# A change to a kernel

A Trainium2 kernel in Tile. Each change is traced through the code before it is run; then its result is given, and at the end why.

## The inputs

From the reference program:

~~~python
D_MODEL = 1024
BATCH = 1
SEQ = 256
DEPTH = 2
CTX_LEN = 256
GRID_W = 64
M_WIDTH = D_MODEL // 2
M_HEAD_DIM = 128
M_HEADS = M_WIDTH // M_HEAD_DIM
N_WIDTH = D_MODEL - M_WIDTH
N_HEAD_DIM = 64
N_HEADS = N_WIDTH // N_HEAD_DIM
MIX_WIDTH = M_WIDTH + N_WIDTH
G_COLS = 4 * M_HEADS
Q_COLS = 2 * M_WIDTH + N_WIDTH
KV_COLS = 2 * M_WIDTH + G_COLS + 2 * N_WIDTH
N_IN = Q_COLS + KV_COLS
CONV_WIDTH = 3
CHUNK = 128
WIN_H = 8
WIN_W = 16
ROPE_AXIS_DIM = M_HEAD_DIM // 2
ROPE_BASE = 10000.0
N_EXPERTS = 16
N_GROUPS = 4
EXPERTS_PER_GROUP = N_EXPERTS // N_GROUPS
TOP_K = 2
MOE_D_FF = 512
NORM_EPS = 1e-6
F_BIAS_LO = 3.0
F_BIAS_HI = 6.0
kernel_name = "hybrid_mlstm_natten_grouped_moe_dit"
_drawn_inputs = setup_inputs
def setup_inputs(seed: int = 0) -> dict:
    key = jax.random.key(seed)
    ks = jax.random.split(key, 24)
    f32 = jnp.float32
    def nrm(k, shape, s):
        return jax.random.normal(k, shape, f32) * s
    gate_base = jnp.concatenate([jnp.zeros((M_HEADS,), f32), jnp.linspace(F_BIAS_LO, F_BIAS_HI, M_HEADS),
                                 jnp.zeros((M_HEADS,), f32), jnp.linspace(F_BIAS_LO, F_BIAS_HI, M_HEADS)])
    return {
        "x": nrm(ks[0], (BATCH, SEQ, D_MODEL), 1.0),
        "c": nrm(ks[1], (BATCH, D_MODEL), 1.0),
        "ctx": nrm(ks[2], (BATCH, CTX_LEN, D_MODEL), 1.0),
        "c_ctx": nrm(ks[3], (D_MODEL,), 1.0),
        "ada_w": nrm(ks[4], (DEPTH, D_MODEL, 6 * D_MODEL), 0.5 * D_MODEL ** -0.5),
        "ada_b": nrm(ks[5], (DEPTH, 6 * D_MODEL), 0.02),
        "norm1_w": 1.0 + nrm(ks[6], (DEPTH, D_MODEL), 0.02),
        "w_in": nrm(ks[7], (DEPTH, D_MODEL, N_IN), D_MODEL ** -0.5),
        "conv_w": nrm(ks[8], (DEPTH, CONV_WIDTH, 2 * M_WIDTH), CONV_WIDTH ** -0.5),
        "conv_b": nrm(ks[9], (DEPTH, 2 * M_WIDTH), 0.02),
        "gate_b": gate_base[None, :] + nrm(ks[10], (DEPTH, G_COLS), 0.1),
        "mnorm_w": 1.0 + nrm(ks[11], (DEPTH, M_WIDTH), 0.02),
        "rpb": nrm(ks[12], (DEPTH, N_HEADS, 2 * WIN_H - 1, 2 * WIN_W - 1), 0.1),
        "w_out": nrm(ks[13], (DEPTH, MIX_WIDTH, D_MODEL), MIX_WIDTH ** -0.5),
        "norm2_w": 1.0 + nrm(ks[14], (DEPTH, D_MODEL), 0.02),
        "router_w": nrm(ks[15], (D_MODEL, N_EXPERTS), D_MODEL ** -0.5),
        "router_b": nrm(ks[16], (N_EXPERTS,), 0.01),
        "exp_w1": nrm(ks[17], (DEPTH, N_EXPERTS, D_MODEL, MOE_D_FF), D_MODEL ** -0.5),
        "exp_w3": nrm(ks[18], (DEPTH, N_EXPERTS, D_MODEL, MOE_D_FF), D_MODEL ** -0.5),
        "exp_w2": nrm(ks[19], (DEPTH, N_EXPERTS, MOE_D_FF, D_MODEL), MOE_D_FF ** -0.5),
        "final_norm_w": 1.0 + nrm(ks[20], (D_MODEL,), 0.02),
    }
def setup_inputs(seed=0):
    import zlib
    import numpy as np
    out = dict(_drawn_inputs(seed))
    spreads = {}
    factors = {'norm1_w': 8.0, 'conv_b': 44.52, 'mnorm_w': 5.593, 'rpb': 8.0, 'final_norm_w': 8.817}
    for name, (base, spread) in spreads.items():
        noise = np.random.default_rng([zlib.crc32(name.encode()), seed]).standard_normal(out[name].shape)
        drawn = base * np.exp(spread * noise) if base else spread * noise
        out[name] = jnp.asarray(drawn.astype(out[name].dtype))
    for name, factor in factors.items():
        out[name] = (out[name] * factor).astype(out[name].dtype)
    return out
~~~

## The kernel

This version passes the check below. Parts that the changes do not touch are left out, as marked.

~~~python
import itertools
from contextlib import ExitStack
import numpy as np
import concourse.bass as bass
import concourse.tile as tile
from concourse import mybir
from concourse.bass import ds
F32 = mybir.dt.float32
F32R = mybir.dt.float32r
BF = mybir.dt.bfloat16
I32 = mybir.dt.int32
AF = mybir.ActivationFunctionType
ALU = mybir.AluOpType
AX = mybir.AxisListType
PSUM = bass.MemoryType.PSUM
DRAM = bass.MemoryType.DRAM
P = 128
D = 1024
KT = D // P
# ... lines 20 to 24 left out
NE = 16
FF = 512
EPS = 1e-6
NEG = -1e30
BIG = 1 << 20
T2, T4 = 8, 3
# ... lines 31 to 36 stand in the diff
ORDER = ((0, 1, 2, 3), (1, 0, 3, 2))
KSCALE = 128.0 ** -0.5
def bcast(ap, shape):
    return ap.to_broadcast(shape)
def weave(main, fill, per):
    due = 0.0
    for i, _ in enumerate(main):
        due += per(i) if callable(per) else per
        while due >= 1:
            due -= 1
            if next(fill, None) is None:
# ... lines 48 to 50 left out
def chain(*gens):
    for g in gens:
        for _ in g:
            yield True
def alternate(a, b):
    gens = [a, b]
    while gens:
        g = gens.pop(0)
        if next(g, None):
            gens.append(g)
            yield True
# ... lines 62 to 64 left out
class Stream:
# ... lines 66 to 72 left out
    def next(self, ahead=None):
        ahead = self.ahead if ahead is None else ahead
# ... lines 75 to 82 left out
class Kernel:
# ... lines 84 to 88 left out
    def constants(self):
# ... lines 90 to 97 left out
        self.ident = p.tile([P, P], F32, name="ident")
        nc.vector.tensor_scalar(self.ident, jp, 0.0, None, op0=ALU.is_equal)
# ... lines 100 to 120 left out
        slots = self.work.tile([P, 512], F32, name="slots_f", tag="t2", bufs=T2)[:, :P]
        nc.gpsimd.iota(slots, pattern=[[1, P]], base=0, channel_multiplier=0,
                       allow_small_or_imprecise_dtypes=True)
        self.slots = p.tile([P, P], F32, name="slots")
# ... lines 125 to 128 left out
        self.rank16 = p.tile([P, 16], F32, name="rank16")
        nc.gpsimd.iota(self.rank16, pattern=[[-1, 16]], base=16, channel_multiplier=0,
                       allow_small_or_imprecise_dtypes=True)
# ... lines 132 to 144 left out
    def load(self, src, queue=None, n=512):
        pool = self.raws[self.nraw % len(self.raws)]
        self.nraw += 1
        t = pool.tile([P, 4, 512], F32, name="raw").rearrange("p a b -> p (a b)")
        (queue or self.nc.sync).dma_start(t, src)
        return t.rearrange("p (k n) -> p k n", n=n)
    def split(self, raw, k, n=2):
        pool = self.hilos[self.nhilo % len(self.hilos)]
        self.nhilo += 1
        hi = pool.tile([P, 2, 512], F32R, name="whi")
        lo = pool.tile([P, 2, 512], F32R, name="wlo")
# ... lines 156 to 158 left out
    def ps(self, dt=F32):
        return self.psum.tile([P, 512], dt, name="ps")
# ... lines 161 to 165 left out
    def ada_bias(self, l, c, n, step):
        src = self.a["ada_b"]
# ... lines 168 to 172 left out
    def ada_chunk(self, acc, raws, i, first, last):
        parts = [raw[:, k] for raw in raws for k in range(raw.shape[1])]
        for k in range(KT):
            q = k % 4
            self.nc.tensor.matmul(acc[q * 32:(q + 1) * 32], self.svec[:, k, 30 - 2 * i:62 - 2 * i], parts[k],
                                  start=first and k < 4, stop=last and k >= 4,
                                  tile_position=(0, 32 * q), skip_group_check=True)
    def ada_norm1(self, l, out, raws):
# ... lines 181 to 186 left out
        S = self.pers.tile([P, KT, 2], F32, name=f"n1S{l}")
        A = self.pers.tile([P, KT, 2], F32, name=f"n1A{l}")
# ... lines 189 to 222 left out
        ps = acc
# ... lines 224 to 228 left out
        ps = self.ps()
# ... lines 230 to 254 left out
    def norm1_T(self, r_, use, rows=None):
# ... lines 256 to 263 left out
        for k in range(0, KT, 2):
            pt = self.ps()
# ... lines 266 to 271 left out
    def norm1_mod(self, l, k, r_, src):
        nc = self.nc
        A, S = self.ada_out[l]
# ... lines 275 to 322 left out
        w = v8(self.raw.tile([P, 4, 512], F32, name="raw"))
        nc.sync.dma_start(w, self.a["w_gates"][l])
        yield True
        hi = v8(self.hilo.tile([P, 2, 512], F32R, name="whi"))
        lo = v8(self.hilo.tile([P, 2, 512], F32R, name="wlo"))
        nc.scalar.copy(hi, w)
        nc.vector.tensor_tensor(lo, w, hi.bitcast(F32), op=ALU.subtract)
        ps = self.ps()
# ... lines 331 to 337 left out
    def conv(self, l, accs, dst, ctx, k_side):
# ... lines 339 to 341 left out
        for i, ps in enumerate(accs):
            j = 4 * k_side + i
            src = ps.rearrange("p (g t) -> p g t", g=2)[:, g0:2]
# ... lines 345 to 369 left out
    def gates(self, l, got):
        nc, w, m = self.nc, self.work, self.mix
        ps = got[0]
        gb = w.tile([64, 2], F32, name="gb")
        nc.gpsimd.dma_start(gb, self.a["gate_cols"][l])
        I = w.tile([P, 512], F32, name="gI", tag="t2", bufs=T2)[:64]
# ... lines 376 to 384 left out
        R = 36
        I, Fr = I[:R], Fr[:R]
# ... lines 387 to 403 left out
        mm = m.tile([R, 8], F32, name="gm")
# ... lines 405 to 423 left out
        at = w.tile([P, 512], F32, name="gat", tag="t2", bufs=T2)[:64]
# ... lines 425 to 450 left out
        self.G = NM, WI, enm, wold
    def mlstm_head(self, h, lat_only):
# ... lines 453 to 455 left out
        tiles = (2, 3) if lat_only else (0, 1, 2, 3)
# ... lines 457 to 459 left out
        for d in range(2):
# ... lines 461 to 470 left out
            wt = w.tile([P, 4, 1], F32, name="wtok", bufs=4)
# ... lines 472 to 483 left out
        for g in range(4):
            s = slice(g * P, (g + 1) * P)
            if g in tiles:
                nc.tensor.matmul(pqk[:, s], self.kT[:, h, s], self.qT[:, h, s], start=True, stop=True,
                                 skip_group_check=True)
# ... lines 489 to 497 left out
        for d in range(2):
            dh = d * 4 + h
            pu = self.ps()
            for c in range(3):
                g = ORDER[d][c]
                nc.tensor.matmul(pu[:, c * 129:c * 129 + 129], KW[d][:, g], self.vt[:, g, h], start=True, stop=True,
                                 skip_group_check=True)
# ... lines 505 to 511 left out
        for d in range(2):
            for half in ((1,) if lat_only else (0, 1)):
                po = self.ps()
                for gi in range(2):
# ... lines 516 to 520 left out
                    if c:
                        nc.tensor.matmul(o, WB[d][:, s], CS[d][:, c - 1], start=False, stop=True,
                                         skip_group_check=True)
                o3 = po[:, :258].rearrange("p (g e) -> p g e", g=2)
                den = w.tile([P, 4], F32, name="den", bufs=4)
                row = d * 32 + h
# ... lines 527 to 530 left out
                for gi in range(2):
                    g = 2 * half + gi
                    dst = hs[:, g, h * P:(h + 1) * P]
# ... lines 534 to 539 left out
    def attention(self, l, tiles, done):
# ... lines 541 to 543 left out
        def scores(g, i):
# ... lines 545 to 548 left out
            if lat and i % 2 == 0:
                self.B = w.tile([P, 64, 4, 4], F32, name="rpbt", tag="t4", bufs=T4)
                src = self.a["rpb_rows"]
# ... lines 552 to 572 left out
                p = w.tile([P, 512], F32, name="pr", tag="t2", bufs=T2)
# ... lines 574 to 576 left out
        def turn(g, i, ps):
            nk = 4 if g >= 2 else 2
            n = nk * P
            out = []
            for j, p in enumerate(ps):
                pT = self.ps()
                for k in range(nk):
                    nc.tensor.transpose(pT[:, k * P:(k + 1) * P], p[:, k * P:(k + 1) * P], self.ident)
                t = self.att.tile([P, 512], F32, name="prT")
                (nc.vector.tensor_copy if j and i % 2 else nc.scalar.copy)(t[:, :n], pT[:, :n])
                out.append(t)
            return out
        def values(g, i, ts):
# ... lines 590 to 593 left out
            for k in range(nk):
                for j in range(2):
                    h, o = 2 * i + j, slice(64 * j, 64 * j + 64)
                    nc.tensor.matmul(pO[o, i * P:(i + 1) * P], self.nv[:, k, h * 64:(h + 1) * 64],
                                     ts[j][:, k * P:(k + 1) * P], start=k == 0, stop=k == nk - 1,
                                     tile_position=(0, 64 * j), skip_group_check=True)
# ... lines 600 to 608 left out
        ps, ts = {}, {}
# ... lines 610 to 617 left out
    def transposed(self, src, dst_hi, dst_lo, s, full=None):
        nc = self.nc
        n = src.shape[1] // P
        for kg in range(0, n, 4):
            m = min(4, n - kg)
            pt = self.ps()
# ... lines 624 to 632 left out
        tiles = (2, 3) if last else (0, 1, 2, 3)
# ... lines 634 to 731 left out
    def mixer_front(self, l, got, pg, st, tok):
# ... lines 733 to 805 left out
        rows = False
        for _ in q:
            rows = rows or next(gates) == "rows"
        for i, _ in enumerate(k):
            if i == 0:
                next(convs[0])
            for _ in range(l + 1):
                rows = rows or next(gates) == "rows"
        while not rows:
            rows = next(gates) == "rows"
# ... lines 816 to 828 left out
    def out_proj(self, l, tiles, mh, ml, pool):
        nc, w = self.nc, self.a["w_out"]
        st = Stream(self, [w[l, half, q] for half in range(2) for q in range(2)])
        def mm(acc, g, k2, part):
# ... lines 833 to 926 left out
    def norm2_cols(self, l, tiles):
        nc, m = self.nc, self.moeA
        nt = len(tiles)
# ... lines 930 to 951 left out
        A = m.tile([P, KT, 2], F32, name="A2c")
        S = m.tile([P, KT, 2], F32, name="S2c")
# ... lines 954 to 963 left out
        for k in range(KT):
            q = k % 4
            nc.tensor.matmul(cols[32 * q:32 * q + 32, 64:66], self.rw[:, k], S[:, k], start=k < 4, stop=k >= 4,
                             tile_position=(0, 32 * q), skip_group_check=True)
# ... lines 968 to 981 left out
    def norm2_turn(self, g, kg):
        nc = self.nc
        pt = self.ps()
        for j in range(4):
            k = kg * 4 + j
            nc.tensor.transpose(pt[:, j * P:(j + 1) * P], self.X[:, g, k * P:(k + 1) * P], self.ident)
        hT = self.work.tile([P, 4, P], F32, name="h2T", tag="t2", bufs=T2)
        self.turned = (nc.scalar.copy if kg else nc.vector.tensor_copy)(hT, pt.rearrange("p (k t) -> p k t", k=4))
        self.h2T[g, kg] = hT
    def norm2_logits(self, l, g, kg):
# ... lines 992 to 996 left out
        for q in range(4):
            nc.tensor.matmul(pl[32 * q:32 * q + 32, :P], self.rwA[r][:, kg * 4 + q], self.h2T[g, kg][:, q], start=kg == 0,
                             stop=kg == 1, tile_position=(0, 32 * q), skip_group_check=True)
# ... lines 1000 to 1005 left out
        self.scored = nc.tensor.matmul(pl[:, P:P + NE], part, self.selrow[:, :NE], start=True, stop=True,
                                       skip_group_check=True)
# ... lines 1008 to 1016 left out
    def norm2_rows(self, l, g, parts=True):
# ... lines 1018 to 1020 left out
        for half in range(2):
            s = slice(half * 512, (half + 1) * 512)
            nc.vector.scalar_tensor_tensor(h2[:, s], self.X[:, g, s], self.r2[:, g:g + 1], self.A2[r][:, s],
# ... lines 1024 to 1029 left out
        else:
            nc.sync.dma_start(self.hd[i * P:(i + 1) * P], h2)
    def norm2_parts(self, g):
        with self.tc.issue_after(self.chosen.ins) if g == 3 else ExitStack():
            self.nc.vector.tensor_tensor(self.h2l[:, g - 2], self.h2, self.h2h[:, g - 2].bitcast(F32), op=ALU.subtract)
# ... lines 1035 to 1043 stand in the diff
        yield from w13(0, 1)
        for e in range(NE):
            yield from w13(e + 1, 0)
            for h in range(2):
                yield w[l, e, 4 + h]
            yield from w13(e + 1, 1)
    def load_rows(self, u):
# ... lines 1051 to 1055 left out
        rows = []
        for i, n in enumerate(("whi", "wlo")):
            t = pool.tile([P, 2, 512], F32, name=n)
            self.nc.sync.dma_start(t.rearrange("p k n -> p (k n)"), u[:, i * 1024:(i + 1) * 1024])
            rows += [t[:, 0], t[:, 1]]
        return rows
    def prefetch(self, n, queue=None):
        while len(self.loaded) < n:
            u = next(self.units, None)
            if u is None:
                break
            self.loaded.append(self.load_rows(u) if self.whole else self.load(u, queue))
    def take(self, n):
        self.prefetch(n)
        u, self.loaded = self.loaded[:n], self.loaded[n:]
        return u
    def moe(self, l):
        nc, tc, a = self.nc, self.tc, self.a
        tiles = (2, 3) if l else (0, 1, 2, 3)
        nt = len(tiles)
        with tc.tile_pool(name=f"moe{l}", bufs=1, reuse_waits="tile") as m, \
                tc.tile_pool(name=f"moe2{l}", bufs=2, reuse_waits="tile") as m2, \
                tc.tile_pool(name=f"raw{l}", bufs=RAW2[l], reuse_waits="tile") as raw2, \
                ExitStack() as rest:
# ... lines 1080 to 1084 left out
            else:
                hilo2 = rest.enter_context(tc.tile_pool(name=f"hilo{l}", bufs=HILO2, reuse_waits="tile"))
# ... lines 1087 to 1090 left out
            with tc.issue_after(self.scored.ins):
# ... lines 1092 to 1095 left out
            def mod5():
                for r in ((0,) if l else (1, 0)):
                    self.mb5[r] = self.X[:, 0] if l else self.moeA.tile([P, D], F32, name="S20" if r else "S21")
# ... lines 1099 to 1103 left out
            else:
                self.experts(l, nt, R, self.hd, self.yd, mod5)
                self.raws = [self.raw]
                with tc.issue_after(self.yread.ins):
# ... lines 1108 to 1111 left out
        self.close_right()
    def route_tables(self, l, nt):
        m = self.moeA
        t = lambda name, shape, dt=F32: m.tile([P, *shape], dt, name="r_" + name)
        n = NE
# ... lines 1117 to 1123 stand in the diff
    def route_tiles(self, l, i):
        nc, V, R, n = self.nc, self.nc.vector, self.R, 2
        t = lambda name, shape: self.moeA.tile([P, n, *shape], F32, name="rt_" + name)
        w = slice(i, i + n)
        each = range(n)
        c = t("col", [8])
        mx, sm, rs, gm, k1, c0, c1 = (c[:, :, j] for j in range(7))
        sc, sel, key, low, pr, gs = t("sc", [NE]), t("sel", [NE]), t("key", [NE]), t("low", [4]), t("pr", [4, 6]), t("gs", [4])
        wide = lambda col, k: bcast(col[:, :, None], [P, n, k])
        V.tensor_reduce(mx, self.logits[:, w], axis=AX.X, op=ALU.max, negate=True)
# ... lines 1134 to 1139 left out
        p6 = pr.rearrange("p n g e -> p (n g) e")
# ... lines 1141 to 1143 left out
        V.tensor_reduce(gs, pr, axis=AX.X, op=ALU.max)
        V.tensor_reduce(gm, gs, axis=AX.X, op=ALU.max)
        for j in each:
            V.scalar_tensor_tensor(key[:, j, 0:4], gs[:, j], gm[:, j:j + 1], self.rank16[:, 0:4], op0=ALU.is_equal,
                                   op1=ALU.mult)
        V.tensor_reduce(k1, key[:, :, 0:4], axis=AX.X, op=ALU.max)
        V.tensor_tensor(low, key[:, :, 0:4], wide(k1, 4), op=ALU.is_lt)
        V.scalar_tensor_tensor(s4, bcast(low.rearrange("p n (g o) -> p (n g) o", o=1), [P, 4 * n, 4]), NEG, s4,
                               op0=ALU.mult, op1=ALU.add)
        O = R["O"]
        for k in range(2):
            V.tensor_reduce(c0, sel, axis=AX.X, op=ALU.max)
            for j in each:
                V.scalar_tensor_tensor(key[:, j], sel[:, j], c0[:, j:j + 1], self.rank16, op0=ALU.is_equal, op1=ALU.mult)
            V.tensor_reduce(c1, key, axis=AX.X, op=ALU.max)
            V.tensor_tensor(O[:, w, k], key, wide(c1, NE), op=ALU.is_equal)
# ... lines 1160 to 1162 left out
        if not l:
            for j in range(i, i + n):
                nc.scalar.mul(R["val"][:, j, :, 0], O[:, j], self.tokp[:, j:j + 1])
                nc.scalar.copy(R["val"][:, j, 1, 1], O[:, j, 1])
        G = nc.gpsimd
        both, wt = t("both", [2, NE]), t("wt", [2])
        with self.tc.issue_after(self.chosen.ins):
            for j in each:
                G.tensor_tensor(both[:, j], O[:, i + j], bcast(sc[:, j, None, :], [P, 2, NE]), op=ALU.mult)
# ... lines 1172 to 1176 left out
                    G.tensor_tensor(R["gate"][:, i + j], R["gw"][:, i + j, 0], R["gw"][:, i + j, 1], op=ALU.add)
    def route_slots(self, l, i):
        V, R, n = self.nc.vector, self.R, 2
        w = slice(i, i + n)
        pp = self.ps()[:, 0:n * NE].rearrange("p (n e) -> p n e", n=n)
        for j in range(n):
            self.earlier(i + j, pp[:, j])
        if l:
            self.routed = V.scalar_tensor_tensor(R["sg"][:, w], pp, 1.0, R["ind"][:, w], op0=ALU.add, op1=ALU.mult)
        else:
            both = self.moeA.tile([P, n, 2, NE], F32, name="rt_both2")
            for c in range(2):
                V.tensor_tensor(both[:, :, c], R["O"][:, w, c], pp, op=ALU.mult)
            V.tensor_reduce(R["slot"][:, w], both, axis=AX.X, op=ALU.add)
            for j in range(n):
                self.slotted(i + j)
    def earlier(self, i, pp):
        nc, R = self.nc, self.R
        for j in range(i + 1):
            nc.tensor.matmul(pp, self.tri if j == i else self.onesb, R["ind"][:, j], start=j == 0,
                             stop=j == i, skip_group_check=True)
    def slotted(self, i, rnd=0):
        R = self.R
        if i == 0:
            R["oh"] = self.moeA.tile([P, R["nt"], 2, P], F32R, name="r_oh")
        for c in range(2):
            self.nc.vector.tensor_scalar(R["oh"][:, i, c], self.slots, float(rnd * P), R["slot"][:, i, c:c + 1],
                                         op0=ALU.add, op1=ALU.is_equal)
    def dispatch(self, tag=""):
        nc, m, R = self.nc, self.m, self.R
        V, nt = nc.vector, R["nt"]
        pd, pw = self.ps(), self.ps()
        each = [(i, c) for i in range(nt) for c in range(2)]
        for i, c in each:
            self.routed_mm = nc.tensor.matmul(pd[:, 0:2 * NE], R["oh"][:, i, c],
                                              R["val"][:, i, c].rearrange("p f e -> p (f e)"), start=(i, c) == each[0],
                                              stop=(i, c) == each[-1], skip_group_check=True)
        z = m.tile([P, 2, NE], F32, name="dispz" + tag)
        idx = m.tile([P, 2, NE], I32, name="idx" + tag)
        d = m.tile([P, 2, NE], F32, name="disp" + tag)
        V.tensor_scalar(z[:, 0], pd[:, 0:NE], 0.0, float(BIG), op0=ALU.is_equal, op1=ALU.mult)
# ... lines 1218 to 1220 left out
        for i, c in each:
            nc.tensor.matmul(pw[:, 0:NE], R["oh"][:, i, c].bitcast(F32), R["gw"][:, i, c], start=(i, c) == each[0],
                             stop=(i, c) == each[-1], skip_group_check=True)
        V.tensor_copy(d[:, 0], pd[:, 0:NE])
        V.tensor_copy(d[:, 1], pw[:, 0:NE])
        return idx, d
    def count(self):
        R, V = self.R, self.nc.vector
        cm = self.m.tile([P, 1], F32, name="r_cm")
        pp = self.ps()[:, 0:R["n"]]
# ... lines 1231 to 1236 stand in the diff
        return self.nc.gpsimd.indirect_dma_start(out=dst, out_offset=None, in_=hd,
                                          in_offset=bass.IndirectOffsetOnAxis(ap=idx, axis=0),
                                          bounds_check=ntok - 1, oob_is_err=False)
    def scatter(self, yd, idx, ntok, src):
        s = self.nc.gpsimd.indirect_dma_start(out=yd, out_offset=bass.IndirectOffsetOnAxis(ap=idx, axis=0),
                                              in_=src, in_offset=None, bounds_check=2 * ntok - 1, oob_is_err=False)
        return s
    def expert_in(self, x, acc):
        nc = self.nc
        acc.extend((self.ps(), self.ps()))
        for h in range(2):
            w13 = self.take(2)
            for q in range(2):
                for i, ps in enumerate(acc):
                    hi, lo = self.split(w13[i], q * 2)
                    for kk in range(2):
# ... lines 1253 to 1256 left out
                        nc.tensor.matmul(ps, xh, lo[:, kk], start=False, stop=k == KT - 1)
                self.aside()
            yield True
    def expert_act(self, acc, gate, n=1):
# ... lines 1261 to 1264 left out
        for j in range(n):
            c, k = slice(j * FF // n, (j + 1) * FF // n), slice(j * 4 // n, (j + 1) * 4 // n)
            nc.scalar.activation(s[:, c], acc[0][:, c], AF.Silu)
            nc.vector.scalar_tensor_tensor(s[:, c], acc[1][:, c], gate, s[:, c], op0=ALU.mult, op1=ALU.mult)
            self.transposed(s[:, c], ah[:, k], al[:, k], slice(0, P))
        return ah, al
    def expert_out(self, aT, py, start, stop):
        nc = self.nc
        ah, al = aT
        w2 = self.take(2)
        for half in range(2):
            for k2 in range(2):
                hi, lo = self.split(w2[half], k2 * 2)
                for kk in range(2):
                    k = k2 * 2 + kk
                    nc.tensor.matmul(py[half], ah[:, k], hi[:, kk], start=start and k == 0, stop=False)
                    nc.tensor.matmul(py[half], al[:, k], hi[:, kk], start=False, stop=False)
                    nc.tensor.matmul(py[half], ah[:, k], lo[:, kk], start=False, stop=stop and k == 3)
# ... lines 1283 to 1286 left out
    def pipeline(self, x_of, gate_of, done, per, between=None):
# ... lines 1288 to 1294 left out
        for e in range(NE):
            if e + 1 < NE:
                begin(e + 1)
            aT = self.expert_act(accs[e], gate_of(e), 1 if e + 1 < NE else 2)
            if between and e + 1 == NE:
                between()
            if e % per == 0:
                py = [self.ps(), self.ps()]
# ... lines 1303 to 1307 left out
    def experts(self, l, nt, R, hd, yd, mod5):
# ... lines 1309 to 1318 left out
        held = self.routed, self.turned
# ... lines 1320 to 1353 left out
        def first(py):
            kept.append(modulated(py, XG[(NE + 1) % 3], XG[NE % 3]))
            for g in (2, 3):
                read(g)
                for s in halves:
                    y = Y[g][:, 0, s]
                    nc.gpsimd.tensor_tensor(y, y, Y[g][:, 1, s], op=ALU.add)
                    nc.vector.tensor_tensor(y, y, self.mb5[0][:, s], op=ALU.mult)
                    nc.vector.tensor_tensor(self.X[:, g, s], self.X[:, g, s], y, op=ALU.add)
            for g in (0, 1):
                read(g)
                for s in halves:
                    y = Y[g][:, 0, s]
                    nc.gpsimd.tensor_tensor(y, y, Y[g][:, 1, s], op=ALU.add)
        def modulated(py, t, y):
            for half, s in enumerate(halves):
                nc.vector.tensor_tensor(t[:, s], py[half], self.mb5[0][:, s], op=ALU.mult)
                nc.scalar.copy(y[:, s], py[half])
            return t, y
        def rows(ps, j, src, g, s):
            nc.tensor.matmul(ps, oht[:, g, j], src[:, s], start=j == 0, stop=j == 1)
            return ps
        def between():
            for g in (2, 3):
                for s in halves:
                    lat[g, s.start] = rows(self.ps(), 0, kept[0][0], g, s)
        def read(g):
            Y[g] = self.rawB.tile([P, 4, 512], F32, name="raw").rearrange("p (c h) n -> p c (h n)", c=2)
            self.yread = nc.sync.dma_start(Y[g], yd.rearrange("(c i p) d -> i p c d", c=2, p=P)[g])
        def combine(py):
            t, y = modulated(py, *(self.work.tile([P, D], F32, name=n, tag="t4", bufs=T4) for n in ("ylat", "y")))
            for g in (2, 3):
                for s in halves:
                    nc.vector.tensor_tensor(self.X[:, g, s], self.X[:, g, s], rows(lat[g, s.start], 1, t, g, s), op=ALU.add)
            self.lat_rows = [self.rstd_row(g) for g in (2, 3)]
            self.lat_done = self.squared, self.summed, self.powed
            with ExitStack() as behind:
                for i in self.lat_done:
                    behind.enter_context(tc.issue_after(i.ins))
                for g in (0, 1):
                    for s in halves:
                        z = Y[g][:, 0, s]
                        ps = rows(rows(self.ps(), 0, kept[0][1], g, s), 1, y, g, s)
                        nc.vector.tensor_tensor(z, z, ps, op=ALU.add)
                        nc.gpsimd.tensor_tensor(z, z, self.mb5[1][:, s], op=ALU.mult)
                        nc.gpsimd.tensor_tensor(self.X[:, g, s], self.X[:, g, s], z, op=ALU.add)
        with tc.issue_after(held[0].ins), tc.issue_after(held[1].ins):
            self.pipeline(x_of, lambda e: d[:, 1, e:e + 1], done, 1, between)
    def experts_blocks(self, l, nt, R, mod5):
        nc, tc, m, m2 = self.nc, self.tc, self.m, self.m2
        V, X = nc.vector, self.X
        halves = [slice(0, 512), slice(512, 1024)]
# ... lines 1406 to 1411 stand in the diff
                for j in range(nt):
                    nc.tensor.matmul(ps[:, n], src[:, j, k * P:(k + 1) * P],
                                     oh[:, j, b, es].rearrange("p e s -> p (e s)"), start=i == 0,
                                     stop=i == 2 * nt - 1, skip_group_check=True)
                    i += 1
        def group(g):
            oh = m2.tile([P, nt, 2, 4, B], F32R, name="goh")
            og = m2.tile([P, nt, 4, B], F32, name="gog")
# ... lines 1420 to 1426 stand in the diff
                ps = self.ps()
                for kk in range(2):
                    gather(ps, slice(kk * 256, kk * 256 + 256), k + kk, oh, 0, slice(0, 4))
                (nc.scalar.copy if k % 4 else V.tensor_copy)(xT[:, k:k + 2],
                                                             ps.rearrange("p (k e s) -> p k e s", k=2, e=4))
# ... lines 1432 to 1443 stand in the diff
            ps = self.ps()
            oht = m2.tile([P, 2, nt, P], F32R, name="goht")
            for pr in range(2):
                for i in range(nt):
                    j = pr * nt + i
                    nc.tensor.transpose(ps[:, j * P:(j + 1) * P], two(i, pr), self.ident)
            nc.scalar.copy(oht, ps.rearrange("p (r i t) -> p r i t", r=2, i=nt))
            G[g] = oh, og, xT, oht, gate
# ... lines 1452 to 1462 stand in the diff
            nc.scalar.activation(s[a], ps[b], AF.Silu)
            if gate is None:
                V.tensor_tensor(s[a], ps[a], s[a], op=ALU.mult)
            else:
                V.scalar_tensor_tensor(s[a], ps[a], gate[a], s[a], op0=ALU.mult, op1=ALU.mult)
            return s[a], self.ident[a, a]
        def turn(s, ident):
            pt = self.ps()
            for j in range(4):
                nc.tensor.transpose(pt[:, j * B:(j + 1) * B], s[:, j * P:(j + 1) * P], ident)
            aT = m2.tile([P, 4, B], F32, name="aT")
            nc.scalar.copy(aT, pt[:, :4 * B].rearrange("p (k s) -> p k s", k=4))
            return aT
        def outer(aT, w):
            py = self.ps()
            for k in range(4):
                pair(py, k, aT[:, k], w[4][k], w[5][k], 4)
            return py
        def rows(y, py):
            for c, s in zip((0, B), halves):
                V.tensor_tensor(y[:, s], py[c:c + B], self.mb5[0][c:c + B, s], op=ALU.mult)
        def extra(e):
            g, j = divmod(e, 4)
            oh, og = G[g][:2]
            ps = self.ps()
            for k in range(KT):
                gather(ps, slice(k * B, (k + 1) * B), k, oh, 1, slice(j, j + 1))
            x = self.work.tile([P, KT, B], F32, name="ex", tag="t2", bufs=T2)
            nc.scalar.copy(x, ps.rearrange("p (k s) -> p k s", k=KT))
            ps = self.ps()
            inner(lambda k: x[:, k], W[e], range(KT), ps)
            aT = turn(*act(ps))
            ps = self.ps()
            for i in range(nt):
                nc.tensor.transpose(ps[:B, i * P:(i + 1) * P], og[:, i, j], self.ident)
            oht = self.work.tile([P, 512], F32, name="eoht", tag="t2", bufs=T2)[:B, :nt * P]
            nc.scalar.copy(oht, ps[:B, :nt * P])
            y = self.work.tile([P, D], F32, name="y", tag="t4", bufs=T4)[:B]
            rows(y, outer(aT, W[e]))
            for i in range(nt):
                for h, s in enumerate(halves):
                    nc.tensor.matmul(acc[i][h], oht[:, i * P:(i + 1) * P], y[:, s], start=False, stop=False,
                                     skip_group_check=True)
        def combine(n, last=False):
            oht = G[n // 2][3][:, n % 2]
            for i in range(nt):
                for h, s in enumerate(halves):
                    if last:
                        nc.tensor.matmul(acc[i][h], oht[:, i].bitcast(F32), Y[n][:, s], start=False, stop=True,
                                         skip_group_check=True)
                    else:
                        for part in Y[n]:
                            nc.tensor.matmul(acc[i][h], oht[:, i], part[:, s], start=False, stop=False,
                                             skip_group_check=True)
# ... lines 1517 to 1523 left out
        def final(i, x):
            ss = self.work.tile([P, 4], F32, name="n2q", bufs=4)
            o = [self.work.tile([P, 512], F32, name="fin", tag="t2", bufs=T2) for _ in range(2)]
            for h, s in enumerate(halves):
                junk = self.work.tile([P, 512], F32, name="junk2", tag="t2", bufs=T2)
                nc.scalar.activation(junk, x[h], AF.Square, accum_out=ss[:, h:h + 1])
                V.tensor_tensor(o[h], x[h], X[:, 1, s], op=ALU.mult)
            V.tensor_scalar(ss[:, 2:3], ss[:, 0:1], 1.0 / D, EPS, op0=ALU.mult, op1=ALU.add)
            V.scalar_tensor_tensor(ss[:, 2:3], ss[:, 1:2], 1.0 / D, ss[:, 2:3], op0=ALU.mult, op1=ALU.add)
            nc.gpsimd.tensor_tensor(ss[:, 3:4], ss[:, 2:3], self.mhalf[:, 0:1], op=ALU.pow)
            nc.scalar.mul(o[0], o[0], ss[:, 3:4])
            V.tensor_scalar(o[1], o[1], ss[:, 3:4], None, op0=ALU.mult)
            for h, s in enumerate(halves):
                nc.sync.dma_start(self.out[i * P:(i + 1) * P, s], o[h])
        def first(e, ks):
# ... lines 1539 to 1571 stand in the diff
            py = outer(aT, W.pop(e))
            rows(Y[n][odd * B:odd * B + B], py)
            if odd and e + 1 < NE:
                parts(n)
            self.prefetch(len(self.raws) - 6)
            self.aside()
            if e + 1 < NE:
                first(e + 1, range(4, KT))
            self.aside()
        combine(n, True)
        for i in range(nt):
            final(i, acc[i])
        for i in range(nt):
            for h, s in enumerate(halves):
                (V.tensor_copy if h else nc.scalar.copy)(X[:, 2 + i, s], acc[i][h])
        v = nc.values_load(R["cnt"][0:1, 0:1], min_val=0, max_val=nt * P)
        with tc.If(v > P):
            self.overflow_rows(l, nt, R)
            for i in range(nt):
                final(i, [X[:, 2 + i, s] for s in halves])
    def add_mod5(self, y, g, half):
# ... lines 1593 to 1596 left out
        nc.vector.tensor_tensor(self.X[:, g, s], self.X[:, g, s], t, op=ALU.add)
    def overflow_expert(self, l, e, src, idx, ntok, gate):
# ... lines 1599 to 1601 left out
        self.gather(src, idx, ntok, xg)
        xT = self.work.tile([P, KT, P], F32, name="oxT", tag="t4", bufs=T4)
        for kg in range(2):
            pt = self.ps()
            for j in range(4):
                k = kg * 4 + j
                nc.tensor.transpose(pt[:, j * P:(j + 1) * P], xg[:, k * P:(k + 1) * P], self.ident)
            nc.vector.tensor_copy(xT[:, kg * 4:kg * 4 + 4], pt.rearrange("p (k t) -> p k t", k=4))
        hps = []
        unit = lambda u, k: a["exp_w"][l, ds(e, 1), u, :, k * 512:(k + 1) * 512].rearrange("o p f -> (o p) f")
        for n in range(2):
            ps = self.ps()
            for k in range(KT):
                wt = self.work.tile([P, 512], F32, name="ow", tag="t2", bufs=T2)
                nc.sync.dma_start(wt, unit(2 * (k // 4) + n, k % 4))
                nc.tensor.matmul(ps, xT[:, k], wt, start=k == 0, stop=k == KT - 1)
# ... lines 1618 to 1621 left out
        pt = self.ps()
        for j in range(4):
            nc.tensor.transpose(pt[:, j * P:(j + 1) * P], s[:, j * P:(j + 1) * P], self.ident)
        aT = self.work.tile([P, 4, P], F32, name="oaT", tag="t2", bufs=T2)
        nc.vector.tensor_copy(aT, pt.rearrange("p (k t) -> p k t", k=4))
        y = self.work.tile([P, D], F32, name="oy", tag="t4", bufs=T4)
        for half in range(2):
            ps = self.ps()
            for k in range(4):
                wt = self.work.tile([P, 512], F32, name="ow", tag="t2", bufs=T2)
# ... lines 1632 to 1644 left out
                f = m.tile([P, NE, 3], F32, name="of")
# ... lines 1646 to 1656 left out
    def overflow_rows(self, l, nt, R):
        nc, tc, m, m2 = self.nc, self.tc, self.m, self.m2
        V, ntok = nc.vector, nt * P
# ... lines 1660 to 1665 left out
        slot = m.tile([P, nt, 2], F32, name="g_slot")
        val = m.tile([P, nt, 2, 3, NE], F32, name="g_val")
# ... lines 1668 to 1673 left out
                V.tensor_tensor(val[:, i, c, 0], O, R["sg"][:, i], op=ALU.mult)
# ... lines 1675 to 1710 left out
    def build(self):
        nc, tc, a = self.nc, self.tc, self.a
        with tc.tile_pool(name="pers", bufs=1) as self.pers, \
                tc.tile_pool(name="raw", bufs=RAW) as self.raw, \
                tc.tile_pool(name="hilo", bufs=2) as self.hilo, \
                tc.tile_pool(name="work", bufs=2) as self.work, \
                tc.tile_pool(name="psum", bufs=8, space=PSUM) as self.psum, \
# ... lines 1718 to 1721 left out
            self.X = self.pers.tile([P, 4, D], F32, name="X")
# ... lines 1723 to 1731 left out
def _consts():
# ... lines 1733 to 1752 left out
    row, col = (t // 64).astype(f), (t % 64).astype(f)
# ... lines 1754 to 1814 left out
~~~

## The check

Each version is built for the chip and then run in the instruction-level simulator with its race detector on. The run must end, and the outputs must be finite and agree with the reference within bounds. A version can fail by a data race, a semaphore race, a deadlock, NaN or inf, wrong values, a read of memory that it has not written, or a refusal by the build. The simulator fills memory that was never written with NaN and refuses most reads of bytes that still belong to an earlier tile. Tile gives a tile its slot at its first write; tiles of one tag take their slots in the order in which the code first writes them, while other ready work may be reordered; a deadlock over slots is found when the kernel is built.

## Change 1, to the kernel above

~~~diff
--- before.py
+++ after.py
@@ -31,6 +31,7 @@
 RAW, RAWB, RAW2, HILO2 = 3, 4, (3, 2), 1
 B = 64
 NPT = 4
+FIXED = 4
 ET = mybir.EngineType
 C_Q, C_MO, C_NQ, C_MK, C_MV, C_NK, C_NV = 0, 512, 1024, 1536, 2048, 2576, 3088
 C_ALL = (C_Q, C_MO, C_NQ, C_MK, C_MV, C_NK, C_NV)
@@ -1035,9 +1036,13 @@
     def weights(self, l):
         w = self.a["exp_w"]
         if l:
-            for e in range(NE):
+            for p in range(NE):
+                x = p
+                if p >= FIXED:
+                    x = self.nc.values_load(self.order[0:1, p - FIXED:p - FIXED + 1], engines=(ET.SP,), min_val=0,
+                                            max_val=NE - 1)
                 for u in range(6):
-                    yield w[l, e, u]
+                    yield w[l, p, u] if p < FIXED else w[l, ds(x, 1), u].rearrange("o p f -> (o p) f")
             return
         w13 = lambda e, h: [w[l, e, 2 * h], w[l, e, 2 * h + 1]] if e < NE else []
         yield from w13(0, 0)
@@ -1117,7 +1122,7 @@
         self.R = R = dict(nt=nt, n=n, O=t("o", [nt, 2, NE]), gw=t("gw", [nt, 2, NE]), ind=t("ind", [nt, n], BF),
                           cnt=t("cnt", [1 + NE], I32))
         if l:
-            R.update(sg=t("sg", [nt, NE]), gate=t("gate", [nt, NE]))
+            R.update(sg=t("sg", [nt, NE]), gate=t("gate", [nt, NE]), cntf=t("cntf", [NE]))
         else:
             R.update(slot=t("slot", [nt, 2]), val=t("val", [nt, 2, 2, NE], F32R))
             self.nc.gpsimd.memset(R["val"].bitcast(F32), 0.0)
@@ -1231,6 +1236,8 @@
         for i in range(R["nt"]):
             self.nc.tensor.matmul(pp, self.onesb, R["ind"][:, i], start=i == 0, stop=i == R["nt"] - 1)
         V.tensor_copy(R["cnt"][:, 1:], pp)
+        if "cntf" in R:
+            V.tensor_copy(R["cntf"], pp)
         V.tensor_reduce(cm, pp, axis=AX.X, op=ALU.max)
         V.tensor_copy(R["cnt"][:, 0:1], cm)
     def gather(self, hd, idx, ntok, dst):
@@ -1406,6 +1413,32 @@
         G, W, A, Y = {}, {}, {}, {}
         slots1 = m.tile([P, 2, B], F32, name="slots1")
         V.tensor_scalar(slots1, self.slots.rearrange("p (b s) -> p b s", b=2), 1.0, None, op0=ALU.add)
+        four = lambda nat, moved: lambda i, g: (moved[:, i, 4 * g - FIXED:4 * g - FIXED + 4] if g else nat[:, i, 0:4])
+        NS = NE - FIXED
+        sgs, gts = m.tile([P, nt, NS], F32, name="sgs"), m.tile([P, nt, NS], F32, name="gts")
+        SG, GT = four(R["sg"], sgs), four(R["gate"], gts)
+        cnts = m.tile([P, NS], I32, name="cnts")
+        self.order = m.tile([P, NS], I32, name="order")
+        def sort():
+            t = lambda name, shape: m.tile([P, *shape], F32, name="so_" + name)
+            key, rank, mat, tmp, val = t("key", [NS]), t("rank", [NS]), t("mat", [NS, NS]), t("tmp", [NS, NS]), t("val", [NS])
+            row = lambda a: bcast(a[:, None, :], [P, NS, NS])
+            col = lambda a: bcast(a[:, :, None], [P, NS, NS])
+            c = R["cntf"][:, FIXED:]
+            V.scalar_tensor_tensor(key, c, 16.0, self.rank16[:, FIXED:], op0=ALU.mult, op1=ALU.add)
+            V.tensor_tensor(tmp, row(key), col(key), op=ALU.is_gt)
+            V.tensor_reduce(rank, tmp, axis=AX.X, op=ALU.add)
+            V.tensor_tensor(mat, row(rank), col(self.slots[:, 0:NS]), op=ALU.is_equal)
+            def moved(dst, src):
+                V.tensor_tensor(tmp, mat, row(src), op=ALU.mult)
+                V.tensor_reduce(dst, tmp, axis=AX.X, op=ALU.add)
+            moved(val, self.rank16[:, FIXED:])
+            V.tensor_scalar(self.order, val, -1.0, 16.0, op0=ALU.mult, op1=ALU.add)
+            moved(val, c)
+            V.tensor_copy(cnts, val)
+            for i in range(nt):
+                moved(sgs[:, i], R["sg"][:, i, FIXED:])
+                moved(gts[:, i], R["gate"][:, i, FIXED:])
         def gather(ps, n, k, oh, b, es):
             i = 0
             for src in (self.h2h, self.h2l):
@@ -1420,7 +1453,7 @@
             for b in range(2):
                 for i in range(nt):
                     V.tensor_tensor(oh[:, i, b], bcast(slots1[:, b, None, :], [P, 4, B]),
-                                    bcast(R["sg"][:, i, 4 * g:4 * g + 4, None], [P, 4, B]), op=ALU.is_equal)
+                                    bcast(SG(i, g)[:, :, None], [P, 4, B]), op=ALU.is_equal)
             yield True
             xT = m2.tile([P, KT, 4, B], F32, name="xT")
             for k in range(0, KT, 2):
@@ -1432,12 +1465,12 @@
                 yield True
             for i in range(nt):
                 nc.gpsimd.tensor_tensor(og[:, i], oh[:, i, 1].bitcast(F32),
-                                        bcast(R["gate"][:, i, 4 * g:4 * g + 4, None], [P, 4, B]), op=ALU.mult)
+                                        bcast(GT(i, g)[:, :, None], [P, 4, B]), op=ALU.mult)
             two = lambda i, pr: oh[:, i, 0, 2 * pr:2 * pr + 2].rearrange("p e s -> p (e s)").bitcast(F32)
             ps = self.ps()
             for pr in range(2):
                 for i in range(nt):
-                    nc.tensor.matmul(ps[:, 4 * pr:4 * pr + 4], two(i, pr), R["gate"][:, i, 4 * g:4 * g + 4],
+                    nc.tensor.matmul(ps[:, 4 * pr:4 * pr + 4], two(i, pr), GT(i, g),
                                      start=i == 0, stop=i == nt - 1, skip_group_check=True)
             gate = m2.tile([P, 2, 4], F32, name="ggate")
             V.tensor_copy(gate, ps[:, 0:8].rearrange("p (r e) -> p r e", r=2))
@@ -1452,11 +1485,13 @@
             yield True
         def pair(o, k, x, wa, wb, n):
             for c, wt in ((0, wa), (B, wb)):
-                nc.tensor.matmul(o[c:c + B], x, wt, start=k == 0, stop=k == n - 1, tile_position=(0, c),
-                                 skip_group_check=True)
+                mm = nc.tensor.matmul(o[c:c + B], x, wt, start=k == 0, stop=k == n - 1, tile_position=(0, c),
+                                      skip_group_check=True)
+            return mm
         def inner(x, w, ks, ps, odd=0):
             for k in ks:
-                pair(ps, k, x(k), w[2 * (k // 4) + 1 - odd][k % 4], w[2 * (k // 4) + odd][k % 4], KT)
+                mm = pair(ps, k, x(k), w[2 * (k // 4) + 1 - odd][k % 4], w[2 * (k // 4) + odd][k % 4], KT)
+            return mm
         def act(ps, odd=0, gate=None):
             a, b = slice(odd * B, odd * B + B), slice(B - odd * B, 2 * B - odd * B)
             s = self.work.tile([P, 512], F32, name="s1", tag="t2", bufs=T2)
@@ -1539,33 +1574,40 @@
             if e not in A:
                 W[e], A[e] = self.take(6), self.ps()
             g, j = divmod(e, 4)
-            inner(lambda k: G[g][2][:, k, j], W[e], ks, A[e], e % 2)
+            return inner(lambda k: G[g][2][:, k, j], W[e], ks, A[e], e % 2)
         acc = self.acc
         self.count()
         run(group(0))
         first(0, range(KT))
+        sort()
         mod5()
         nc.gpsimd.dma_start(X[:, 1], self.row_bcast("final_norm_w", 0, D))
-        value = lambda e: nc.values_load(R["cnt"][0:1, 1 + e:2 + e], engines=(ET.PE, ET.Activation, ET.DVE), min_val=0,
-                                         max_val=nt * P)
+        seven = FIXED + nt * P * 2 // (B + 1)
+        def value(e):
+            src = R["cnt"][0:1, 1 + e:2 + e] if e < FIXED else cnts[0:1, e - FIXED:e - FIXED + 1]
+            return nc.values_load(src, engines=(ET.PE, ET.Activation, ET.DVE), min_val=0, max_val=nt * P)
         v = value(0)
         for e in range(NE):
             n, odd = divmod(e, 2)
+            if e < seven:
+                with tc.If(v > B):
+                    extra(e)
             turned = act(A.pop(e), odd, G[e // 4][4][:, n % 2, e % 4:e % 4 + 1])
-            with tc.If(v > B):
-                extra(e)
             self.prefetch(len(self.raws) - 2)
-            if e + 1 < NE:
+            if e + 1 < seven:
                 v = value(e + 1)
             if e % 4 == 0 and e + 4 < NE:
                 self.side.append(group(e // 4 + 1))
             if e + 1 < NE:
                 while (e + 1) // 4 not in G:
                     self.aside()
-                first(e + 1, range(0, 4))
-            aT = turn(*turned)
-            if not odd and e:
-                combine(n - 1)
+                begun = first(e + 1, range(0, 4))
+            with ExitStack() as behind:
+                if e + 1 < NE:
+                    behind.enter_context(tc.issue_after(begun.ins))
+                aT = turn(*turned)
+                if not odd and e:
+                    combine(n - 1)
             self.aside()
             if not odd:
                 Y[n] = self.work.tile([P, D], F32, name="yp", tag="t4", bufs=T4)
~~~

### Trace

1. Hunks in order.
 - `FIXED = 4`: a constant.
 - `weights`: for layer 1 the unit address at positions 4 to 15 comes from `self.order`, loaded on SP.
 - `route_tables`: new F32 tile `cntf` [P,16] in `moeA`.
 - `count`: one more copy from PSUM `pp` to `cntf`.
 - `experts_blocks` head: `sgs`, `gts`, `cnts`, `order` and `sort()`, all in pool `m`.
 - `group`: `SG` and `GT` replace direct slices of `sg` and `gate`.
 - `pair`, `inner`, `first` return the last matmul.
 - Main loop: `sort()` after `first(0, ...)`, the `If` moved ahead of `act` and limited to `e < seven`, and `turn`/`combine` put behind `begun`.

2. Arithmetic of the sort. `rank16` is an iota with step -1 and base 16, so it holds 16-j, and `rank16[:, 4:]` holds 12..1. `key = 16*c + rank16`, with c at most 256, so keys are distinct integers below 2^24. `tmp[a,b] = key[b] > key[a]`, and the sum over b is the number of larger keys: rank 0 is the largest count. `mat[a,b] = rank[b] == slots[a]` needs `slots` to start at 0. Its iota has base 0, and `slots1 = slots + 1` is compared with `sg = (pp + 1) * ind`, which agrees. So each row of `mat` has exactly one 1, and `moved` returns the source at the expert of that rank. `order = -val + 16`, where val = 16 - x for expert x, so order = x, in 4..15. This is exact in fp32 and in I32.

3. Do all partitions sort alike? `count` multiplies `onesb` with `ind` and accumulates over the two tiles. `onesb` is the operand that `earlier` uses to total whole earlier tiles, so every partition of `pp` holds the same totals. `order[0:1]` and `cnts[0:1]` therefore describe the same permutation that partition 77 applies to its own `sg` row.

4. Shapes. `c`, `key`, `rank`, `val` are [P,12]; `mat` and `tmp` are [P,12,12]. `row` broadcasts [P,1,12] and `col` [P,12,1], the same form as `wide`. The reduce over X gives [P,12], matching `sgs[:, i]`. All operands are fp32 SBUF on VectorE, starting at partition 0; only `order` and `cnts` are I32 outputs. `cntf`'s PSUM source is one input, legal for VectorE by the Trainium skill's PSUM page. `tmp` is rewritten 2+2nt times on one tile; the Trainium skill's VectorE page says a same-engine read-after-write needs a semaphore, and Tile tracks these as ordinary tile accesses.

5. Who writes before the first read? `self.count()` writes `cntf`; `sort()` comes after it and reads `cntf`, `sg`, `gate`. `group(0)` takes the `nat` branch (g = 0), so running before `sort()` it reads neither `sgs` nor `gts`. `group(1)` is appended at e = 0, after `sort()`; it takes `moved[:, i, 0:4]`; g = 3 takes 8:12. All are inside 12 columns.

6. Can the generator reach p = 4 before `self.order` exists? Position 4 starts at the 25th unit. `prefetch(len(self.raws) - 2)` bounds the outstanding units by the number of raw slots. A unit is 8 KiB per partition, and the SBUF page gives about 208 KiB usable, much of it held by `X` (16 KiB), `work` and others. Holding 25 unread units would need 200 KiB. Before `sort()` only expert 0's six have been taken, and they still occupy their slots until its matmuls are done. At e = 0 the request reaches 6 + L - 2, already after `sort()`. The read is always traced after the write.

7. The dynamic address. `w[l, ds(x, 1), u].rearrange("o p f -> (o p) f")` is the form in `overflow_expert`'s `unit`, giving [128, 2048]; `load_rows` slices `u[:, i * 1024:(i + 1) * 1024]` from it. x is loaded only on SP. The printed transfers are `self.nc.sync.dma_start`, as is the default in `load`. Lines 1051-1055 are left out; nothing printed gives another queue for these units. x stays live over six units, also across an `If`. SP's wait on `sort` is behind no weight that `sort` needs, since `sort` needs only routing data.

8. Do weights, tables and counts agree by position? Position 6: weights of expert `order[2]`, `SG` column 4*1-4+2 = 2, gate column 2, `cnts[0:1, 2]`. They agree. `goht`, `gog` and `ggate` all derive from `oh` and `GT`, so `combine` returns the rows to the right tokens. `overflow_rows` reads the untouched `R["sg"]`, in natural order.

9. Is the cut at `seven` too low? `nt * P * 2` = 512 assignments; 512 // 65 = 7, since eight experts over 64 would need 520. seven = 11. Positions 0..3 are always tested; of the twelve sorted positions, 4..10 are the seven largest. Position 11 cannot exceed 64. `value(e + 1)` is loaded up to e = 9, `cnts` column 6. No second block is lost.

10. The moved `If`. Now `A[e]` is unread while `extra(e)` runs. Banks: eight, `acc` holds four, `A[e]` one, three free. `extra` uses five successive tiles: gather, inner, turn, transposes, outer. Each is copied out before or while the next is made, so two live at once suffice. A suspended `group` holds none: its gate tile is copied to `ggate` and its transposes to `goht` within the same stretch. In `t2` the block needs `ex`, `s1`, `eoht` of eight slots, and the outer `s1` now comes after them. The accumulation in `A[e]` has ended (k = 7 has stop), and `extra` starts groups only in other banks; its `acc` matmuls have start=False. Its `first_mm` zero regions cannot reach `A[e]`, by the PSUM page.

11. Can `issue_after(begun.ins)` close a cycle? `begun` is the last matmul of `first(e + 1, range(0, 4))`. It needs units 0 and 1 of e+1, `xT` and bank `A[e + 1]`. The block holds `turn`'s transposes and `combine(n - 1)`. `outer(aT, W[e])` still needs units 4 and 5 of e. Unit 6e+7 in a ring of L slots waits for unit 6e+7-L; L exceeds 6, as `prefetch(len(self.raws) - 6)` implies, so that unit is at or before 6e, used by `first(e)` or the finished `extra`. The bank wait: `acc` 4, `A[e + 1]` 1, leaving three, and `A[e]` is freed by `act` already traced. The edge runs in trace order, so no reversed dependency.

12. Ends of the loop. e = 0: `combine` is skipped. e = 4: `first(5)` first, then `combine(1)` reads `G[0][3]`, and only then does `aside` start `group(2)`, which reuses `G[0]`'s buffers of two. e = 15: no `first`, the `ExitStack` is empty, `begun` is not read.

13. Space: `m` gains about 1.6 KiB and `moeA` 64 bytes. The total cannot be formed from the printed lines; growth is small.

14. Weighing. No fault was found. The riskiest new access is SP's read of `self.order` inside the lazily run generator; step 6 closes it through the prefetch bound and the `sort()` line ahead of the loop. Left over are the unseen queue lines of `load_rows` and the unformed space total. The forecast is that the version passes.

Verdict before the run: it passes the check (chance of passing: 82 in 100).

### Result

The version deadlocked.

~~~text
DeadlockException: Deadlock detected!
Tile raw_9533 (needed by I-9534, InstDMACopy from kernel.py::150) is waiting for a slot of tag 'raw' (without tag= or offset=, a tile's tag is its name) of pool 'rawB1' (bufs=4); all of that tag's slots are held by raw_9284, raw_9286, raw_9288, raw_9290.
Tile raw_9587 (needed by I-9588, InstDMACopy from kernel.py::150) is waiting for a slot of tag 'raw' (without tag= or offset=, a tile's tag is its name) of pool 'raw' (bufs=3); all of that tag's slots are held by raw_9292, raw_9294, raw_9296.
Tile whi_9713 (needed by I-9714, InstDMACopy from kernel.py::1064) is waiting for a slot of tag 'whi' (without tag= or offset=, a tile's tag is its name) of pool 'hilo' (bufs=2); all of that tag's slots are held by whi_9302, whi_9306.
Tile wlo_9715 (needed by I-9716, InstDMACopy from kernel.py::1064) is waiting for a slot of tag 'wlo' (without tag= or offset=, a tile's tag is its name) of pool 'hilo' (bufs=2); all of that tag's slots are held by wlo_9304, wlo_9308.
Tile raw_9709 (needed by I-9710, InstDMACopy from kernel.py::150) is waiting for a slot of tag 'raw' (without tag= or offset=, a tile's tag is its name) of pool 'raw1' (bufs=2); all of that tag's slots are held by raw_9298, raw_9300.
Tile goh_10280 (needed by I-10282, InstTensorTensor from kernel.py::1455) is waiting for a slot of tag 'goh' (without tag= or offset=, a tile's tag is its name) of pool 'moe21' (bufs=2); all of that tag's slots are held by goh_9324, goh_9569.
Tile ps_9447 (needed by I-9446, BassTileConditionalBlock from kernel.py::1593) is waiting for a slot of tag 'ps' (without tag= or offset=, a tile's tag is its name) of pool 'psum' (bufs=8); only 5 of that tag's slots are held (by ps_9212, ps_9213, ps_9214, ps_9215, ps_9387), but this control-flow block can't start until as many are free as its body uses.
If the tiles on a line above must be live at the same time, raise bufs= for their tag or give some of them another tag.
[cut]
~~~

## Trying a fix

The message is cut, but its `ps` line decides. Block I-9446 at line 1593, `with tc.If(v > B)`, cannot start: five of eight `ps` slots are held and its body needs more than the three left. The held tiles ps_9212 to ps_9215 are likely the four `acc` tiles, and ps_9387 likely `A[0]`. The change put `act(A.pop(e), ...)` behind the `If`. The block is one scheduling unit, and the reader that frees `A[e]` waits for it, while it waits for a slot. Step 10 asked only how many tiles of `extra` are live together; its body writes five in turn, and the block reserves its slots beforehand. The raw, whi, wlo and goh lines likely queue behind it. The repair frees `A[e]` before the `If`: eight less four leaves four, as in the passing order.

~~~diff
--- before.py
+++ after.py
@@ -1590,8 +1590,8 @@
         for e in range(NE):
             n, odd = divmod(e, 2)
+            turned = act(A.pop(e), odd, G[e // 4][4][:, n % 2, e % 4:e % 4 + 1])
             if e < seven:
                 with tc.If(v > B):
                     extra(e)
-            turned = act(A.pop(e), odd, G[e // 4][4][:, n % 2, e % 4:e % 4 + 1])
             self.prefetch(len(self.raws) - 2)
             if e + 1 < seven:
~~~

With `act` first, only the four `acc` tiles stay held at the `If`, which is the count the passing kernel had. The outer `s1` is again held across the block in `t2`, also as before. The sort, the dynamic weight order, the cut at `seven` and the edge to `begun` stay. Their new risk is a second fault hidden by this early stop, in that edge or in the unseen queue lines of `load_rows`; the recount of the ring and of the banks finds none. Chance of passing: 85 in 100.

The patched version passed the check.

The run confirms that restoring `act` ahead of the `If` is enough; it was not run on a chip. The patch cures the fault for the check and adds no order that the first kernel lacked. It gives up one part of the change, the place of the `If` before `act`; the sort, the dynamic order, `seven` and `issue_after(begun.ins)` stay. The roles given to the held tiles, and the remark on the other waiting lines, are likely readings.

## Why change 1 failed

The rule that decides comes from the message: a control-flow block starts only when as many slots are free as its body uses. The first kernel met it because `act` ran ahead and left four slots free. That version and the patched one pass with four where three failed, so the block likely needs four; how the builder counts is not printed.

On a chip. The build stops while the instructions are being ordered, so no program exists and nothing reaches a chip.

The trace in hindsight. Step 10 went wrong. It counted the banks correctly, "eight, `acc` holds four, `A[e]` one, three free", and five tiles in the body, then closed with "so two live at once suffice". It assumed that the block's need falls to what is live at once, as in straight code. Four free slots did serve five tiles, but three did not.

The printed diff showed the warning: the moved `act` line had freed `A[e]` ahead of the block. Step 10 also noted that "the outer `s1` now comes after them", yet did not ask whether `act` could still run before the block. It cannot: `act` first writes `s1` of tag `t2`, the code now writes the tiles `ex`, `s1` and `eoht` of that tag inside the block before it, and tiles of one tag are first written in code order.

Step 11 searched for a cycle only around `issue_after(begun.ins)`, after the block; its bank count comes too late. Step 14 then named the `self.order` read as the riskiest access, and the patched version passed with that read unchanged.

To carry over. When a change moves a Tile `If` ahead of the instruction that frees a tile of a tag that the body also uses, count that tag's slots held on entry and compare the free ones with what the block needs before it can start. That can be more than what is live at once in code order; the number of tiles that the body makes is a safe bound, though not always what the block needs. Then check whether the freeing instruction can run before the block at all.
